# A change to a kernel

A Trainium2 kernel in raw Bass. Each change is traced through the code before it is run; then its result is given, and at the end why.

## The inputs

From the reference program:

~~~python
D_MODEL = 1024
BATCH = 1
SEQ = 256
DEPTH = 2
GRID_W = 64
CTX_LEN = 256
CHUNK = 128
Q_BLOCK = 128
ROPE_THETA = 10000.0
EPS = 1e-6
A_GROUPS = 4
A_GROUP_DIM = 128
A_WIDTH = A_GROUPS * A_GROUP_DIM
B_HEADS = 4
B_KV_HEADS = 2
B_HEAD_DIM = 128
B_Q_WIDTH = B_HEADS * B_HEAD_DIM
B_KV_WIDTH = B_KV_HEADS * B_HEAD_DIM
AB_IN_WIDTH = 2 * A_WIDTH + B_Q_WIDTH + 2 * B_KV_WIDTH
AB_OUT_WIDTH = A_WIDTH + B_Q_WIDTH
C_HEADS = 8
C_Q_RANK = 384
C_KV_RANK = 256
C_NOPE = 128
C_ROPE = 64
C_V = 128
D_FF = 2816
N_EXPERTS = 8
TOP_K = 2
D_FF_EXPERT = 3584
kernel_name = 'hybrid_gmlp_gqa_mla_moe_diffusion_trunk'
_drawn_inputs = setup_inputs
def setup_inputs(seed: int = 0) -> dict:
    key = jax.random.key(seed)
    keys = iter(jax.random.split(key, 40))
    f32 = jnp.float32
    def normal(shape, scale):
        return jax.random.normal(next(keys), shape, f32) * scale
    def gain(shape):
        return 1.0 + normal(shape, 0.02)
    ne = (DEPTH + 1) // 2
    no = DEPTH // 2
    return {
        'x': normal((BATCH, SEQ, D_MODEL), 1.0),
        'c': normal((BATCH, D_MODEL), 1.0),
        'ctx': normal((BATCH, CTX_LEN, D_MODEL), 1.0),
        'c_ctx': normal((D_MODEL,), 1.0),
        'ada_w': normal((DEPTH, D_MODEL, 6 * D_MODEL), 0.5 * D_MODEL ** -0.5),
        'ada_b': normal((DEPTH, 6 * D_MODEL), 0.02),
        'g_pre_mix': gain((DEPTH, D_MODEL)),
        'g_post_mix': gain((DEPTH, D_MODEL)),
        'g_pre_ffn': gain((DEPTH, D_MODEL)),
        'g_post_ffn': gain((DEPTH, D_MODEL)),
        'ab_w_in': normal((ne, D_MODEL, AB_IN_WIDTH), D_MODEL ** -0.5),
        'a_norm_g': gain((ne, A_WIDTH)),
        'a_ws': normal((ne, A_GROUPS, CHUNK, CHUNK), CHUNK ** -0.5),
        'a_bs': normal((ne, A_GROUPS, CHUNK), 0.02),
        'b_qnorm_g': gain((ne, B_HEAD_DIM)),
        'b_knorm_g': gain((ne, B_HEAD_DIM)),
        'ab_w_out': normal((ne, AB_OUT_WIDTH, D_MODEL), AB_OUT_WIDTH ** -0.5),
        'ffn_w_in': normal((ne, D_MODEL, 2 * D_FF), D_MODEL ** -0.5),
        'ffn_w_out': normal((ne, D_FF, D_MODEL), D_FF ** -0.5),
        'mla_w_dq': normal((no, D_MODEL, C_Q_RANK), D_MODEL ** -0.5),
        'mla_qnorm_g': gain((no, C_Q_RANK)),
        'mla_w_uq': normal((no, C_Q_RANK, C_HEADS * (C_NOPE + C_ROPE)), C_Q_RANK ** -0.5),
        'mla_w_dkv': normal((no, D_MODEL, C_KV_RANK + C_ROPE), D_MODEL ** -0.5),
        'mla_kvnorm_g': gain((no, C_KV_RANK)),
        'mla_w_ukv': normal((no, C_KV_RANK, C_HEADS * (C_NOPE + C_V)), C_KV_RANK ** -0.5),
        'mla_w_o': normal((no, C_HEADS * C_V, D_MODEL), (C_HEADS * C_V) ** -0.5),
        'moe_router': normal((no, D_MODEL, N_EXPERTS), D_MODEL ** -0.5),
        'moe_w_in': normal((no, N_EXPERTS, D_MODEL, 2 * D_FF_EXPERT), D_MODEL ** -0.5),
        'moe_w_out': normal((no, N_EXPERTS, D_FF_EXPERT, D_MODEL), D_FF_EXPERT ** -0.5),
    }
def setup_inputs(seed=0):
    import zlib
    import numpy as np
    out = dict(_drawn_inputs(seed))
    spreads = {}
    factors = {'g_pre_mix': 2.855,
     'g_post_mix': 2.866,
     'g_post_ffn': 5.996,
     'a_norm_g': 3.491,
     'a_bs': 3.044,
     'b_qnorm_g': 8.0,
     'b_knorm_g': 7.067,
     'mla_qnorm_g': 6.852,
     'mla_kvnorm_g': 3.679}
    for name, (base, spread) in spreads.items():
        noise = np.random.default_rng([zlib.crc32(name.encode()), seed]).standard_normal(out[name].shape)
        drawn = base * np.exp(spread * noise) if base else spread * noise
        out[name] = jnp.asarray(drawn.astype(out[name].dtype))
    for name, factor in factors.items():
        out[name] = (out[name] * factor).astype(out[name].dtype)
    return out
~~~

## The kernel

This version passes the check below. Parts that the changes do not touch are left out, as marked.

~~~python
from contextlib import ExitStack
import numpy as np
import concourse.bass as bass
from concourse import mybir
ALU = mybir.AluOpType
ACT = mybir.ActivationFunctionType
AXX = mybir.AxisListType.X
F32 = mybir.dt.float32
F32R = mybir.dt.float32r
BF16 = mybir.dt.bfloat16
I32 = mybir.dt.int32
U32 = mybir.dt.uint32
P = 128
D = 1024
KD = D // P
SEQ = 256
CTX = 256
NTOK = SEQ + CTX
NB = NTOK // P
LB = SEQ // P
GRID_W = 64
EPS = 1e-6
HD = 128
CROPE = 64
CQ, CKV = 384, 256
# ... lines 26 to 28 left out
UNIT = 2048
RAW = 6
SPL = 3
# ... lines 32 to 34 left out
N_ADA = 0
N_ABIN = N_ADA + 2 * 24
N_ABOUT = N_ABIN + 8
N_FIN = N_ABOUT + 4
N_FOUT = N_FIN + 22
N_MLA = N_FOUT + 11
N_MOE = N_MLA + 13
C_ID, C_TRI, C_IOTA = 0, 128, 256
C_CB, C_SB = 512, 768
C_CC, C_SC = 1024, 1152
C_SEL, C_BC, C_EPS, C_I8 = 1280, 1282, 1538, 1539
C_N = 1552
def constants():
# ... lines 48 to 52 left out
    row, col = (tok // GRID_W).astype(np.float32), (tok % GRID_W).astype(np.float32)
# ... lines 54 to 71 left out
def trunk(nc, x, c, ctx, c_ctx, ada_w, ada_b, g_pre_mix, g_post_mix, g_pre_ffn, g_post_ffn,
# ... lines 73 to 76 left out
    with es:
        def sb(name, shape, dt=F32):
            return es.enter_context(nc.sbuf_tensor(name, shape, dt))
        def sem(name):
            return es.enter_context(nc.semaphore(name))
        raw = [sb(f"raw{i}", [P, UNIT]) for i in range(RAW)]
        high = [sb(f"high{i}", [P, UNIT], F32R) for i in range(SPL)]
        low = [sb(f"low{i}", [P, UNIT], F32R) for i in range(SPL)]
        X = sb("X", [P, NB, D])
        ah = sb("ah", [P, KD * NTOK], F32R)
        al = sb("al", [P, KD * NTOK], F32R)
        tmp = sb("tmp", [P, 2 * 512])
        K = sb("K", [P, C_N])
        mixc = sb("mixc", [P, 1280])
        vec = sb("vec", [P, 64])
        modc = sb("modc", [P, 2, 2, 2, KD, 2])
        scol = sb("scol", [P, 2, 2, KD, 2])
        sc = sb("sc", [P, 160])
# ... lines 95 to 97 left out
        work = sb("work", [P, 11 * 1024])
        PS = es.enter_context(nc.psum_tensor("PS", [P, 8, 512], F32))
        gg_dram = nc.dram_tensor("gg_scratch", [6, P, D], F32).ap()
        ident = K[:, C_ID:C_ID + P]
        xn = work[:, 0:NB * D].rearrange("p (b d) -> p b d", b=NB)
        raw_loaded = [sem(f"raw_loaded{i}") for i in range(RAW)]
        high_made = sem("high_made")
        low_made = [sem(f"low_made{i}") for i in range(SPL)]
        unit_used = sem("unit_used")
        def load_unit(sp, n, src, it=0):
            if n >= RAW:
                m = makers(n)
                sp.wait_ge(low_made[n % SPL], m * ((n - RAW) // SPL + 1) + it * (2 * m))
            dst = raw[n % RAW][:, 0:src.shape[1] * src.shape[2]].rearrange("p (a n) -> p a n", a=src.shape[1])
            sp.dma_start(dst, src).then_inc(raw_loaded[n % RAW], 16)
        def split_high(act, n, it=0, width=UNIT):
            act.wait_ge(raw_loaded[n % RAW], 16 * (n // RAW + 1) + it * 16)
            if n >= SPL:
                act.wait_ge(unit_used, n - SPL + 1 + it * 6)
            act.activation(high[n % SPL][:, 0:width], raw[n % RAW][:, 0:width], ACT.Copy).then_inc(high_made, 1)
        def makers(n):
            return 2 if n % SPL == SPL - 1 else 1
        def split_low(eng, n, it, c0, c1):
            eng.wait_ge(high_made, n + 1 + it * 6)
            eng.tensor_tensor(low[n % SPL][:, c0:c1], raw[n % RAW][:, c0:c1],
                              high[n % SPL][:, c0:c1].bitcast(F32), ALU.subtract).then_inc(low_made[n % SPL], 1)
        def vector_low(dve, n, it=0, width=UNIT):
            split_low(dve, n, it, 0 if makers(n) == 1 else width // 2, width)
        def pool_low(pool, n, it=0, width=UNIT):
            split_low(pool, n, it, 0, width // 2)
        def unit_ready(pe, n, it=0):
            m = makers(n)
            pe.wait_ge(low_made[n % SPL], m * (n // SPL + 1) + it * (2 * m))
# ... lines 131 to 136 left out
        ahk = ah[:, :].rearrange("p (k t) -> p k t", k=KD)
        alk = al[:, :].rearrange("p (k t) -> p k t", k=KD)
# ... lines 139 to 161 left out
        hh = work[:, 6144:7168].rearrange("p (a n) -> p a n", a=2)
        yg = work[:, 7168:8192]
        SEL = work[:, 8192:8448].rearrange("p (b n) -> p b n", b=2)
        SELT = work[:, 8448:8704]
        RT = work[:, 8704:8768].rearrange("p (k n) -> p k n", k=KD)
        rs = work[:, 8768:9024]
        tab = work[:, 9024:9024 + 6 * (NE + 1)].rearrange("p (t b e) -> p t b e", t=3, b=LB)
        zero16 = work[:, 9216:9472].bitcast(BF16)
        anb, qgb, kgb = mixc[:, 0:512], mixc[:, 512:640], mixc[:, 640:768]
        wsT = mixc[:, 768:1280].rearrange("p (g i) -> p g i", g=4)
        XC = X[:, 2:4, :].rearrange("p b d -> p (b d)")
        sgf = tmp[:, :].rearrange("p (a n) -> p a n", a=2)
        fh = ah[:, 0:2048].rearrange("p (a t) -> p a t", a=4)
        fl = al[:, 0:2048].rearrange("p (a t) -> p a t", a=4)
        cqh, cql = (t[:, 0:768].rearrange("p (k t) -> p k t", k=3) for t in (ah, al))
        ckh, ckl = (t[:, 768:1792].rearrange("p (k t) -> p k t", k=2) for t in (ah, al))
        och, ocl = (t[:, 2048:4096].rearrange("p (k t) -> p k t", k=8) for t in (ah, al))
        xgh, xgl = (t[:, 0:1024].rearrange("p (k t) -> p k t", k=KD) for t in (ah, al))
        hth, htl = (t[:, 1024:2048].rearrange("p (a t) -> p a t", a=2) for t in (ah, al))
        s = {}
        for name in """consts_loaded pack_loaded x_loaded bias_loaded mixc_loaded gpost_loaded gg_loaded gg_stored0 gg_stored1
                rt_loaded out_stored
                pack_turned vec_ready silu_ready act_high act_ready rows_copied cols_done cols_ready
                gate_done gate_made ws_turned ws_ready dve_step
                gelu_made q_copied kv_copied gn_ms gn_root vn_ready mix_done gated cat_turned
                cat_high cat_low qk_turned qk_ready qn_ready kn_ready
                g_done u_done silu_made hid_made fd_high fd_ready
                c_copied c_turned c_scaled c_high c_ready kr_ready kr_turned kr_copied
                qr_done qr_copied qr_ready qr_turned qr_moved qn_done qn_moved kv_done kv_moved
# ... lines 191 to 222 stand in the diff
            dve.wait_ge(s["squared"], squares[2 * i] + nb)
            dve.tensor_scalar(sc[:, MS:MS + nb], sc[:, SS:SS + nb], 1.0 / D, EPS, ALU.mult, ALU.add).then_inc(s["mean_made"], 1)
# ... lines 225 to 269 stand in the diff
            dve.tensor_scalar(sc[:, MS:MS + nb], sc[:, SS:SS + nb], 1.0 / D, EPS, ALU.mult, ALU.add).then_inc(s["mean_made"], 1)
            dve.wait_ge(s["root_made"], 2 * i + 1 + 1)
# ... lines 272 to 281 stand in the diff
        PT = [[work[:, 6144:7168], work[:, 7168:8192]], [tmp[:, :], mixc[:, 0:1024]]]
        qrT = XC[:, 1024:2048].rearrange("p (h t) -> p h t", h=4)
        ATT = [dict(n=16, scale=HD ** -0.5), dict(n=16, scale=(HD + CROPE) ** -0.5)]
        MX, NBI, SUM, REC = 16, 32, 48, 64
        def att_keys(a, i):
            return (0, NTOK) if a == 1 or i < 8 else (SEQ, CTX)
        def att_pe(pe, a):
            m = att[a]
            n = ATT[a]["n"]
            def scores(i):
# ... lines 292 to 295 left out
                if a == 0:
                    h, t0 = (i // 2) % 4, (SEQ if i >= 8 else 0) + (i % 2) * P
# ... lines 298 to 303 left out
            def turn(i):
# ... lines 305 to 311 left out
                last.then_inc(m["turned"], 1)
            def values(h):
                k0, nk = att_keys(a, 2 * h)
                pe.wait_ge(m["pt"], 2 * h + 2)
                if h >= 2:
                    pe.wait_ge(m["low"], h - 1)
# ... lines 318 to 334 left out
        def att_act(act, a):
            m = att[a]
            n = ATT[a]["n"]
            def exp(i):
                nk = att_keys(a, i)[1]
                act.wait_ge(m["bias"], i + 1)
                if i >= 2:
                    act.wait_ge(m["turned"], i - 1)
                act.activation(PB[a][:, (i % 2) * 512:(i % 2) * 512 + nk], PS[:, i % 2, 0:nk], ACT.Exp,
                               bias=sc[:, NBI + i:NBI + i + 1], scale=ATT[a]["scale"],
                               accum_out=sc[:, SUM + i:SUM + i + 1]).then_inc(m["exp"], 1)
            def copy(i):
                nk = att_keys(a, i)[1]
                h = i // 2
                act.wait_ge(m["turned"], i + 1)
# ... lines 350 to 352 left out
                act.activation(pt[:, 0:nk // P, (i % 2) * P:(i % 2 + 1) * P],
                               PS[:, 2 + i % 2, 0:nk].rearrange("p (k q) -> p k q", q=P), ACT.Copy).then_inc(m["pt"], 1)
            def upper(h):
                act.wait_ge(m["o"], h + 1)
                act.activation(att_out(a, h, (ahk, och)), PS[:, 4 + h % 2, 0:256], ACT.Copy).then_inc(m["high"], 1)
# ... lines 358 to 364 left out
        def att_dve(dve, a, link):
            m = att[a]
            n = ATT[a]["n"]
            def peak(i):
# ... lines 369 to 371 left out
                dve.tensor_scalar(sc[:, NBI + i:NBI + i + 1], sc[:, MX + i:MX + i + 1], -ATT[a]["scale"], None,
                                  ALU.mult).then_inc(m["bias"], 1)
            def norm(i):
# ... lines 375 to 378 left out
                dve.tensor_scalar(p, p, sc[:, REC + i:REC + i + 1], None, ALU.mult).then_inc(m["p"], 1)
            def lower(h):
                dve.wait_ge(m["high"], h + 1)
                dve.tensor_tensor(att_out(a, h, (alk, ocl)), PS[:, 4 + h % 2, 0:256],
                                  att_out(a, h, (ahk, och)).bitcast(F32), ALU.subtract).then_inc(m["low"], 1)
# ... lines 384 to 398 left out
        MLA_W = [4 * CQ] * 2 + [4 * (CKV + CROPE)] * 2 + [1536] * 3 + [2048] * 2 + [2048] * 4
# ... lines 400 to 414 left out
        def _(sp):
            sp.dma_start(K[:, :], consts).then_inc(s["consts_loaded"], 16)
            pk = tmp[:, 0:P]
            for r, n, src in ((0, 8, c[0].rearrange("(k p) -> k p", p=P)), (8, 8, c_ctx.rearrange("(k p) -> k p", p=P)),
# ... lines 419 to 422 left out
                sp.dma_start(pk[r:r + n, :], src).then_inc(s["pack_loaded"], 16)
# ... lines 424 to 443 left out
            for j in range(9, 11):
                fin_pair(N_FIN + 2 * j, 0, j * 256)
            for j in range(11):
                load_unit(sp, N_FOUT + j, fout[:, 2 * j:2 * j + 2, :])
            for j in range(13):
                load_unit(sp, N_MLA + j, mla_src(j))
            def visit(v, e):
                wi, wo_ = rows_of(moe_w_in[0, e]), rows_of(moe_w_out[0, e])
                def up(n, it, col):
                    for j in range(4):
                        load_unit(sp, n + j, wi[:, 4 * (j % 2):4 * (j % 2) + 4, bass.ds(col + (j // 2) * D_FFE, FCH)], it)
                def down(n, it, blk):
                    for j in range(2):
                        load_unit(sp, n + j, wo_[:, bass.ds(blk + 2 * j, 2), :], it)
                up(U0, v * NCH, 0)
                with sp.Fori(0, 3) as i:
# ... lines 460 to 463 left out
            with sp.Fori(0, NE) as e:
                visit(e, e)
            sp.wait_ge(s["route_ready"], 1)
            with sp.Fori(0, NE) as e:
                n = sp.value_load(cnt[0:1, bass.ds(e, 1)], min_val=0, max_val=SEQ)
                with sp.If(n > P):
                    visit(e + NV, e)
                with sp.Else():
                    for j in range(6):
                        r = (N_MOE + j) % RAW
# ... lines 474 to 480 stand in the diff
        def _(pool):
            assert N_ADA == 0
            pool_low(pool, 2)
            pool_low(pool, 5)
# ... lines 485 to 499 stand in the diff
                    pool_low(pool, first, e * NCH + i)
                    pool_low(pool, first + 3, e * NCH + i)
            pool.wait_ge(s["route_ready"], 1)
            with pool.Fori(0, NE) as e:
                n = pool.value_load(cnt[0:1, bass.ds(e, 1)], min_val=0, max_val=SEQ)
                with pool.If(n > P):
                    with pool.Fori(0, NCH) as i:
                        pool_low(pool, first, (e + NV) * NCH + i)
                        pool_low(pool, first + 3, (e + NV) * NCH + i)
# ... lines 509 to 514 stand in the diff
                act.dma_start(X[:, 2 * b:2 * b + 2, :], src.rearrange("(b p) d -> p b d", p=P)).then_inc(s["x_loaded"], 16)
            for q in range(3):
                act.dma_start(modrows[32 * q + 4:32 * q + 5, :].rearrange("p (l a n) -> p l a n", l=2, n=512),
                              ada_b.rearrange("l (a q n) -> q l a n", q=3, n=512)[q:q + 1]).then_inc(s["bias_loaded"], 16)
            for j, g in enumerate((g_post_mix, g_post_ffn)):
                for l in range(2):
                    act.dma_start(gpost[:, 2 * j + l, :], g[l].partition_broadcast(P)).then_inc(s["gpost_loaded"], 16)
# ... lines 522 to 524 left out
            act.dma_start(work[:, 10240:10752].rearrange("p (g i) -> p g i", g=4),
# ... lines 526 to 529 left out
            act.activation(act4[:, :, 0:2], sil[:, :, :].rearrange("p s k -> p k s"), ACT.Copy).then_inc(s["act_high"], 1)
# ... lines 531 to 535 left out
            for n in range(N_ABIN, N_ABIN + 3):
# ... lines 537 to 541 left out
            for ch in range(4):
                for j in range(3 if ch == 0 else 2 * ch + 3, min(2 * ch + 5, 8)):
                    split_high(act, N_ABIN + j)
                act.wait_ge(unit_used, N_ABIN + 2 * ch + 2)
                for b in range(NB):
# ... lines 547 to 549 left out
                    else:
                        act.activation((Q, KV)[ch - 2][:, b, :], src, ACT.Copy).then_inc(s[("q_copied", "kv_copied")[ch - 2]], 1)
                if ch >= 2:
                    act.wait_ge(s["gn_ms"], ch - 1)
                    act.activation(sc[:, 96:112], sc[:, 96:112], ACT.Sqrt).then_inc(s["gn_root"], 1)
            for g in range(4):
                act.wait_ge(s["cat_turned"], g + 1)
                act.activation(ahk[:, g, :], PS[:, 2 + g % 2, :], ACT.Copy).then_inc(s["cat_high"], 1)
            for n in range(N_ABOUT, N_ABOUT + 3):
                split_high(act, n)
            for h in range(6):
                if h == 4:
                    act.wait_ge(s["gn_ms"], 3)
                    act.activation(sc[:, 96:104], sc[:, 96:104], ACT.Sqrt).then_inc(s["gn_root"], 1)
                act.wait_ge(s["qk_turned"], h + 1)
                act.activation(qT[:, h, :] if h < 4 else kT[:, h - 4, :], PS[:, 6 + h % 2, :], ACT.Copy).then_inc(s["qk_ready"], 1)
# ... lines 566 to 573 left out
            def ffn_silu(f0, it):
                if f0 % 2 == 0:
                    act.wait_ge(s["g_done"], f0 // 2 + 1 + it * 3)
                else:
                    act.wait_ge(unit_used, N_FIN + f0 + it * 6)
# ... lines 579 to 591 left out
            act.wait_ge(unit_used, N_FIN + 22)
            def hidden_high(f):
                act.wait_ge(s["hid_made"], f + 1)
                act.activation(fh[:, f % 4, :], HID[:, f, :], ACT.Copy).then_inc(s["fd_high"], 1)
# ... lines 596 to 608 left out
            act.wait_ge(unit_used, N_MLA + 2)
            for b in range(2):
                act.activation(cqn[:, b, :], PS[:, b, 0:CQ], ACT.Copy).then_inc(s["c_copied"], 1)
            act.wait_ge(unit_used, N_MLA + 4)
            for b in range(NB):
                act.activation(ckvn[:, b, :], PS[:, 2 + b, 0:CKV], ACT.Copy).then_inc(s["c_copied"], 1)
                act.activation(kr2[:, b, 0:CROPE], PS[:, 2 + b, CKV:CKV + CROPE], ACT.Copy).then_inc(s["c_copied"], 1)
# ... lines 616 to 618 left out
            act.activation(sc[:, 96:102], sc[:, 96:102], ACT.Sqrt).then_inc(s["gn_root"], 1)
            for k in range(5):
                act.wait_ge(s["c_scaled"], k + 1)
                dst = cqh[:, k, :] if k < 3 else ckh[:, k - 3, :]
                act.activation(dst, tmp[:, (k % 2) * 512:(k % 2) * 512 + (256 if k < 3 else 512)], ACT.Copy).then_inc(s["c_high"], 1)
            act.wait_ge(s["kr_turned"], 1)
            act.activation(krT, PS[:, 7, :], ACT.Copy).then_inc(s["kr_copied"], 1)
            for b in range(2):
                act.wait_ge(s["qr_done"], b + 1)
                act.activation(qrt[:, b, :], PS[:, b, :], ACT.Copy).then_inc(s["qr_copied"], 1)
            for h in range(8):
                act.wait_ge(*((s["qn_done"], h + 1) if h < 7 else (unit_used, N_MLA + 7)))
                act.activation(qnT[:, h, :], PS[:, 2 + h % 4, 0:256], ACT.Copy).then_inc(s["qn_moved"], 1)
            for n in range(N_MLA + 7, N_MLA + 9):
                split_high(act, n, 0, MLA_W[n - N_MLA])
            for p in range(4):
                act.wait_ge(s["qr_turned"], p + 1)
                act.activation(qrT[:, p, :], PS[:, 6 + p % 2, 0:256], ACT.Copy).then_inc(s["qr_moved"], 1)
            for j in range(16):
                act.wait_ge(*((s["kv_done"], j + 1) if j < 15 else (unit_used, N_MLA + 9)))
                dst = knT[:, j, :] if j < 8 else V1[:, (j - 8) // 2, ((j - 8) % 2) * 512:((j - 8) % 2 + 1) * 512]
                act.activation(dst, PS[:, j % 6, :], ACT.Copy).then_inc(s["kv_moved"], 1)
            for n in range(N_MLA + 9, N_MLA + 12):
                split_high(act, n)
            att_act(act, 1)
            act.wait_ge(att[1]["o"], 8)
            act.dma_start(GGm, gg_dram[4]).then_inc(s["gg_loaded"], 16)
            split_high(act, N_MLA + 12)
# ... lines 647 to 653 stand in the diff
            def tokens(g, hf):
                act.wait_ge(s["xg_scaled"], g * 2 + hf + 1)
                act.activation(xgh[:, 4 * hf:4 * hf + 4, :].rearrange("p k t -> p (k t)"),
                               tmp[:, hf * 512:(hf + 1) * 512], ACT.Copy).then_inc(s["xg_high"], 1)
            def visit(v, chained):
                split_high(act, U0 + 3, v * NCH)
                silu(U0 + 2, v * NCH, 0)
                def body(n, it, par):
                    for j in range(3):
                        split_high(act, n + j, it)
                    turned(it + (n - UC) // 6 + 1, 1 - par)
# ... lines 665 to 676 left out
                turned(v * NCH + NCH, 0)
# ... lines 678 to 683 left out
            def turned(count, par):
                act.wait_ge(s["ht_done"], count)
                act.activation(hth[:, par, :], PS[:, 4, :], ACT.Copy).then_inc(s["ht_high"], 1)
# ... lines 687 to 696 left out
            with act.Fori(0, NE) as e:
                n = act.value_load(cnt[0:1, bass.ds(e, 1)], min_val=0, max_val=SEQ)
# ... lines 699 to 705 left out
                with act.Else():
                    act.wait_ge(high_made, N_MOE + v * VISIT)
# ... lines 708 to 711 left out
            res_act(act, 3, lambda b: ACC[:, b, :], (s["acc_made"], 2 * NE + 2))
        @block.vector
        def _(dve):
            class Link:
                n = 0
                def __call__(self, ins):
# ... lines 718 to 727 stand in the diff
            dve.tensor_copy(vec[:, 0:57], PS[:, 7, 0:57]).then_inc(s["vec_ready"], 1)
            dve.wait_ge(s["act_high"], 1)
            dve.tensor_tensor(act4[:, :, 2:4], sil[:, :, :].rearrange("p s k -> p k s"),
                              act4[:, :, 0:2].bitcast(F32), ALU.subtract).then_inc(s["act_ready"], 1)
            def ada_chunk(q, units, col):
                dve.wait_ge(unit_used, units)
                dve.tensor_copy(modrows[32 * q:32 * q + 4, bass.ds(col, 512)], PS[0:4, q, :]).then_inc(s["rows_copied"], 1)
# ... lines 735 to 744 left out
            for l in range(2):
                for w in range(2):
                    for t in range(2):
                        for kh in range(2):
                            o = 2 * (((l * 2 + w) * 2 + t) * KD + 4 * kh)
                            last = dve.tensor_copy(modc[:, l, w, t, 4 * kh:4 * kh + 4, :].rearrange("p k s -> p (k s)"),
                                                   PS[:, 5 + row(l, 3 * w + t, 4 * kh)[0], o:o + 8])
            last.then_inc(s["cols_ready"], 1)
            dve.wait_ge(s["cols_ready"], 1)
            for l in range(2):
                for w in range(2):
                    g = vec[:, 16 + 16 * w + 8 * l:24 + 16 * w + 8 * l].unsqueeze(2).broadcast_to([P, KD, 2])
# ... lines 757 to 760 left out
            last.then_inc(s["cols_ready"], 1)
            dve.wait_ge(s["gpost_loaded"], 64)
            for i in range(6):
# ... lines 764 to 767 left out
                dve.tensor_tensor(ggmake[:, i % 2, :], ps_rows(i % 2), gpost[:, gp, :], ALU.mult).then_inc(s["gate_made"], 1)
# ... lines 769 to 787 left out
            def mean_squares(v, groups):
# ... lines 789 to 792 left out
                dve.tensor_scalar(sc[:, 96:96 + groups], sc[:, 96:96 + groups], 1.0 / P, EPS, ALU.mult, ALU.add).then_inc(s["gn_ms"], 1)
# ... lines 794 to 803 left out
            dve.tensor_tensor(V, V, anb.unsqueeze(1).broadcast_to([P, NB, 512]), ALU.mult).then_inc(s["vn_ready"], 1)
            dve.wait_ge(s["q_copied"], NB)
# ... lines 806 to 824 left out
            for g in range(4):
                dve.wait_ge(s["cat_high"], g + 1)
                dve.tensor_tensor(alk[:, g, :], PS[:, 2 + g % 2, :], ahk[:, g, :].bitcast(F32), ALU.subtract).then_inc(s["cat_low"], 1)
            dve.wait_ge(s["kv_copied"], NB)
# ... lines 829 to 834 left out
            dve.tensor_scalar(sc[:, 96:104], sc[:, 96:104], 1.0 / P, EPS, ALU.mult, ALU.add).then_inc(s["gn_ms"], 1)
# ... lines 836 to 856 left out
            def ffn_hidden(f0, f, it):
# ... lines 858 to 860 left out
                else:
                    dve.wait_ge(unit_used, N_FIN + f0 + 1 + it * 6)
                dve.tensor_tensor(HID[:, bass.ds(f, 1), :].rearrange("p a t -> p (a t)"), sgf[:, f0 % 2, :],
                                  PS[:, 2 * (f0 % 2) + 1, :], ALU.mult).then_inc(s["hid_made"], 1)
# ... lines 865 to 874 left out
            def hidden_low(f):
                dve.wait_ge(s["fd_high"], f + 1)
                dve.tensor_tensor(fl[:, f % 4, :], HID[:, f, :], fh[:, f % 4, :].bitcast(F32), ALU.subtract).then_inc(s["fd_ready"], 1)
# ... lines 878 to 893 left out
            dve.tensor_scalar(sc[:, 98:102], sc[:, 98:102], 1.0 / CKV, EPS, ALU.mult, ALU.add).then_inc(s["gn_ms"], 1)
# ... lines 895 to 909 left out
            def c_lower(k):
# ... lines 911 to 913 left out
                dve.tensor_tensor(d, tmp[:, (k % 2) * 512:(k % 2) * 512 + w], u.bitcast(F32), ALU.subtract).then_inc(s["c_ready"], 1)
            for k in range(5):
# ... lines 916 to 919 left out
                dve.tensor_scalar(tmp[:, (k % 2) * 512:(k % 2) * 512 + w], PS[:, 6 + k % 2, 0:w], vec[:, 48 + k:49 + k], None,
                                  ALU.mult).then_inc(s["c_scaled"], 1)
# ... lines 922 to 976 left out
            def hidden(count, n, it, par):
                dve.wait_ge(s["esilu_made"], count)
                dve.wait_ge(unit_used, n + it * 6)
                dve.tensor_tensor(hh[:, par, :], sg[:, par, :], PS[:, 2 * par + 1, :], ALU.mult).then_inc(s["h_made"], 1)
            def turned(count, par):
                dve.wait_ge(s["ht_high"], count)
                dve.tensor_tensor(htl[:, par, :], PS[:, 4, :], hth[:, par, :].bitcast(F32), ALU.subtract).then_inc(s["ht_ready"], 1)
# ... lines 984 to 989 left out
            def scaled(g, hf):
# ... lines 991 to 995 left out
            def tokens(g, hf):
                dve.wait_ge(s["xg_high"], g * 2 + hf + 1)
                dve.tensor_tensor(xgl[:, 4 * hf:4 * hf + 4, :].rearrange("p k t -> p (k t)"), tmp[:, hf * 512:(hf + 1) * 512],
                                  xgh[:, 4 * hf:4 * hf + 4, :].rearrange("p k t -> p (k t)").bitcast(F32),
                                  ALU.subtract).then_inc(s["xg_ready"], 1)
            def accumulate(w):
                dve.wait_ge(s["scattered"], w + 2)
                dve.wait_ge(s["acc_made"], w + 2)
                dve.tensor_tensor(ACC.rearrange("p b n -> p (b n)"), ACC.rearrange("p b n -> p (b n)"),
                                  PS[:, 2:6, :].rearrange("p a n -> p (a n)"), ALU.add).then_inc(s["acc_made"], 1)
            def visit(v, e, chained):
# ... lines 1007 to 1034 left out
                dve.wait_ge(unit_used, N_MOE + VISIT + v * VISIT)
                dve.wait_ge(s["selt_copied"], v + 1)
                dve.tensor_scalar(yg, PS[:, 6:8, :].rearrange("p a n -> p (a n)"), gslot, None, ALU.mult).then_inc(s["y_gated"], 1)
# ... lines 1038 to 1074 left out
        def _(pe):
            pe.wait_ge(s["consts_loaded"], 16)
            pe.wait_ge(s["pack_loaded"], 16 * 7)
            pe.transpose(PS[:, 7, 0:57], tmp[0:57, 0:P], K[0:57, C_ID:C_ID + 57]).then_inc(s["pack_turned"], 1)
# ... lines 1079 to 1097 left out
            for l in range(2):
                for w in range(2):
                    for t in range(2):
                        for k in range(KD):
                            q, col = row(l, 3 * w + t, k)
                            o = 2 * (((l * 2 + w) * 2 + t) * KD + k)
                            last = pe.matmul(PS[:, 5 + q, o:o + 2], modrows[32 * q:32 * q + 5, col:col + P],
                                             K[32 * q:32 * q + 5, C_SEL:C_SEL + 2], start=True, stop=True)
            last.then_inc(s["cols_done"], 1)
            for i, (l, part, st) in enumerate(((0, 2, 0), (0, 2, 1), (0, 5, 0), (0, 5, 1), (1, 2, 0), (1, 5, 0))):
                if i >= 2:
                    pe.wait_ge(s["gate_made"], i - 1)
                for hf in range(2):
                    q, col = row(l, part, 4 * hf)
                    last = pe.matmul(PS[:, 2 * (i % 2) + hf, :], K[32 * q:32 * q + 5, C_BC + st * P:C_BC + (st + 1) * P],
                                     modrows[32 * q:32 * q + 5, col:col + 512], start=True, stop=True)
                last.then_inc(s["gate_done"], 1)
            pe.wait_ge(s["mixc_loaded"], 64)
            pe.wait_ge(s["cols_ready"], 1)
            for g in range(4):
                last = pe.transpose(PS[:, 6, g * P:(g + 1) * P], work[:, 10240 + g * P:10240 + (g + 1) * P], ident)
            last.then_inc(s["ws_turned"], 1)
# ... lines 1120 to 1126 stand in the diff
                    unit_ready(pe, u)
                    wh, wl = halves(u, 4)
                    for b in range(NB):
                        if kh == 0 and ch >= 2:
                            pe.wait_ge(s["gelu_made"], (ch - 2) * NB + b + 1)
                        for k in range(4):
                            kk = 4 * kh + k
                            last = product(pe, PS[:, (ch % 2) * 4 + b, :], ahk[:, kk, b * P:(b + 1) * P],
                                           alk[:, kk, b * P:(b + 1) * P], wh[:, k, :], wl[:, k, :],
                                           kk == 0, kk == KD - 1)
                    last.then_inc(unit_used, 1)
            pe.wait_ge(s["vn_ready"], 1)
            pe.wait_ge(s["q_copied"], NB)
            for b in range(NB):
# ... lines 1141 to 1146 left out
            pe.wait_ge(s["gated"], NB)
            for g in range(4):
                if g >= 2:
                    pe.wait_ge(s["cat_low"], g - 1)
                for b in range(NB):
                    last = pe.transpose(PS[:, 2 + g % 2, b * P:(b + 1) * P], U[:, b, g * P:(g + 1) * P], ident)
                last.then_inc(s["cat_turned"], 1)
            pe.wait_ge(s["qn_ready"], 1)
            pe.wait_ge(s["kv_copied"], NB)
            for h in range(6):
# ... lines 1157 to 1160 left out
                for b in range(NB):
                    t = Q[:, b, h * P:(h + 1) * P] if h < 4 else KV[:, b, (h - 4) * P:(h - 3) * P]
                    last = pe.transpose(PS[:, 6 + h % 2, b * P:(b + 1) * P], t, ident)
# ... lines 1164 to 1167 left out
            pe.wait_ge(att[0]["low"], 8)
            for j in range(4):
                u = N_ABOUT + j
                unit_ready(pe, u)
                wh, wl = halves(u, 2)
                for b in range(NB):
                    for k in range(2):
                        kk = 2 * j + k
                        for hf in range(2):
# ... lines 1177 to 1185 stand in the diff
                    for gu in range(2):
                        if j == 0:
                            unit_ready(pe, n + gu, it)
                        if gu == 0 and f >= 2:
                            pe.wait_ge(s["hid_made"], f - 1 + it * 6)
                        wh, wl = (t[:, :, j * P:(j + 1) * P] for t in halves(n + gu, KD))
                        for k in range(KD):
                            last = product(pe, PS[:, 2 * (f % 2) + gu, :], wh[:, k, :], wl[:, k, :], ahk[:, k, :], alk[:, k, :],
                                           k == 0, k == KD - 1)
                        last.then_inc(s[("g_done", "u_done")[gu]] if j == 0 else unit_used, 1)
            for j in range(3):
                ffn_pair(2 * j, N_FIN + 2 * j, 0)
            with pe.Fori(0, 2) as i:
                for j in range(3):
                    ffn_pair(6 + 2 * j, N_FIN + 6 + 2 * j, i)
            for j in range(9, 11):
                ffn_pair(2 * j, N_FIN + 2 * j, 0)
            pe.wait_ge(s["hid_made"], 22)
            for d in range(11):
                u = N_FOUT + d
                unit_ready(pe, u)
                wh, wl = halves(u, 2)
                for k in range(2):
                    f = 2 * d + k
                    pe.wait_ge(s["fd_ready"], f + 1)
                    for b in range(NB):
                        for hf in range(2):
# ... lines 1213 to 1221 stand in the diff
                wh, wl = halves(u, 4, MLA_W[j])
                w = CQ if j < 2 else CKV + CROPE
                for b in range(LB if j < 2 else NB):
                    for k in range(4):
                        kk = 4 * (j % 2) + k
                        last = product(pe, PS[:, b if j < 2 else 2 + b, 0:w], ahk[:, kk, b * P:(b + 1) * P],
                                       alk[:, kk, b * P:(b + 1) * P], wh[:, k, :], wl[:, k, :], kk == 0, kk == KD - 1)
# ... lines 1229 to 1231 left out
            for k in range(5):
                if k >= 2:
                    pe.wait_ge(s["c_scaled"], k - 1)
                for b in range(LB if k < 3 else NB):
                    t = cqn[:, b, k * P:(k + 1) * P] if k < 3 else ckvn[:, b, (k - 3) * P:(k - 2) * P]
                    last = pe.transpose(PS[:, 6 + k % 2, b * P:(b + 1) * P], t, ident)
                last.then_inc(s["c_turned"], 1)
            pe.wait_ge(s["c_scaled"], 4)
            for b in range(NB):
                last = pe.transpose(PS[:, 7, b * P:(b + 1) * P], kr2[:, b, :], ident)
            last.then_inc(s["kr_turned"], 1)
            for j in range(3):
                unit_ready(pe, N_MLA + 4 + j)
            pe.wait_ge(s["c_ready"], 3)
            uq = [[t.rearrange("p a (h d) -> p (a h) d", h=8) for t in halves(N_MLA + 4 + k, 1, 1536)] for k in range(3)]
            for b in range(LB):
# ... lines 1248 to 1261 left out
            pe.wait_ge(s["qr_ready"], LB)
# ... lines 1263 to 1272 left out
            ukv = [[t.rearrange("p a (h d) -> p (a h) d", h=8) for t in halves(N_MLA + 7 + k, 1)] for k in range(2)]
# ... lines 1274 to 1290 left out
            pe.wait_ge(att[1]["low"], 8)
            for j in range(4):
                u = N_MLA + 9 + j
                unit_ready(pe, u)
                wh, wl = halves(u, 2)
                for b in range(LB):
                    for k in range(2):
                        kk = 2 * j + k
                        for hf in range(2):
# ... lines 1300 to 1308 stand in the diff
                    for t in (ahk, alk):
                        last = pe.matmul(PS[:, 0, 8 * b:8 * b + 8], t[:, k, b * P:(b + 1) * P].bitcast(F32), RT[:, k, :],
                                         start=(k == 0 and t is ahk), stop=(k == KD - 1 and t is alk))
            last.then_inc(s["logits_done"], 1)
            pe.wait_ge(s["mask_made"], 1)
            mk = [tab[:, 1, b, 0:NE] for b in range(LB)]
            ones = rs[:, 64:192]
            tri = K[:, C_TRI:C_TRI + P]
# ... lines 1317 to 1322 left out
            def turn(count, par):
                pe.wait_ge(s["h_made"], count)
                for j in range(4):
                    last = pe.transpose(PS[:, 4, j * P:(j + 1) * P], hh[:, par, j * P:(j + 1) * P], ident)
# ... lines 1327 to 1399 left out
            with pe.Fori(0, NE) as e:
# ... lines 1401 to 1405 left out
                with pe.Else():
                    pe.wait_ge(unit_used, N_MOE + v * VISIT)
# ... lines 1408 to 1428 left out
~~~

## The check

Each version is built for the chip and then run in the instruction-level simulator with its race detector on. The run must end, and the outputs must be finite and agree with the reference within bounds. A version can fail by a data race, a semaphore race, a deadlock, NaN or inf, wrong values, a read of memory that it has not written, or a refusal by the build. The simulator fills memory that was never written with NaN and refuses most reads of bytes that still belong to an earlier tile.

## Change 1, to the kernel above

~~~diff
--- before.py
+++ after.py
@@ -191,32 +191,67 @@
                 logits_done route1 route_exp mask_made pos_done route_ready
                 sel_made gathered selt_done xg_scaled xg_high xg_ready selt_copied
                 esilu_made h_made ht_done ht_high ht_ready y_gated scattered acc_made
-                resid_done squared mean_made root_made""".split():
+                resid_done resid_pool y_scaled y_done squared mean_made root_made""".split():
             s[name] = sem(name)
         PRE = [(NB, 0, 0), (NB, 0, 1), (NB, 1, 0), (LB, 1, 1)]
-        pre = [{n: sem(f"pre{i}_{n}") for n in "xn turned scaled high low".split()} for i in range(4)]
+        pre = [{n: sem(f"pre{i}_{n}") for n in "xn turned scaled act_scaled high low pool_low".split()} for i in range(4)]
         RES = [(NB, 0), (NB, 2), (LB, 4), (LB, 5)]
         squares = [0]
         for i in range(4):
             squares += [squares[-1] + PRE[i][0], squares[-1] + PRE[i][0] + RES[i][0]]
         att = [{n: sem(f"att{i}_{n}") for n in "scored bias exp p turned pt o high low".split()} for i in range(2)]
         SS, MS, RSTD = 0, 4, 8
+        junk = ah[:, 3072:4096]
+        SCR = [tmp[:, 0:512], tmp[:, 512:1024], work[:, 6144:6656], work[:, 6656:7168]]
+        OLD = [0, 2, 4, 5]
+        RDONE = [0, 2, 4, 5]
+        YDONE = [0, 3, 6]
+        def x_ready(eng, i, b):
+            eng.wait_ge(s["resid_done" if b % 2 else "resid_pool"], OLD[i - 1] + b // 2 + 1)
+        def act_warm(act, col):
+            act.activation(sc[:, col:col + 1], K[:, C_EPS:C_EPS + 1], ACT.Sqrt)
         def pre_act(act, i):
+            nb, layer, place = PRE[i]
+            m = pre[i]
+            if i == 0:
+                act_warm(act, 155)
+                act.wait_ge(s["x_loaded"], 32)
+            for b in range(nb):
+                if i:
+                    x_ready(act, i, b)
+                if b:
+                    act.wait_ge(s["squared"], squares[2 * i] + b)
+                act.activation(junk, X[:, b, :], ACT.Square, accum_out=sc[:, SS + b:SS + b + 1]).then_inc(s["squared"], 1)
+            act.wait_ge(s["mean_made"], 2 * i + 1)
+            act.activation(sc[:, MS:MS + nb], sc[:, MS:MS + nb], ACT.Sqrt).then_inc(s["root_made"], 1)
+            def upper(k):
+                act.wait_ge(m["scaled"], k + 1)
+                if nb > LB:
+                    act.wait_ge(m["act_scaled"], k + 1)
+                act.activation(ahk[:, k, 0:nb * P], SCR[k % 4][:, 0:nb * P], ACT.Copy).then_inc(m["high"], 1)
+            if i == 0:
+                act.wait_ge(s["cols_ready"], 2)
+            for k in range(KD):
+                if nb > LB:
+                    act.wait_ge(m["turned"], k + 1)
+                    if k >= 4:
+                        low_ready(act, i, k - 4)
+                    act.activation(SCR[k % 4][:, SEQ:], PS[:, k, SEQ:], ACT.Identity,
+                                   bias=modc[:, layer, place, 0, k, 1:2], scale=scol[:, layer, place, k, 1:2]).then_inc(m["act_scaled"], 1)
+                if k:
+                    upper(k - 1)
+            upper(KD - 1)
+        def low_ready(eng, i, k):
+            eng.wait_ge(pre[i]["pool_low" if k % 2 else "low"], k // 2 + 1)
+        def pre_low(eng, i, k):
             nb = PRE[i][0]
             m = pre[i]
-            if i == 0:
-                act.wait_ge(s["x_loaded"], 32)
-            else:
-                act.wait_ge(s["resid_done"], [0, 4, 8, 10][i])
-            for b in range(nb):
-                if b:
-                    act.wait_ge(s["squared"], squares[2 * i] + b)
-                act.activation(tmp[:, :], X[:, b, :], ACT.Square, accum_out=sc[:, SS + b:SS + b + 1]).then_inc(s["squared"], 1)
-            act.wait_ge(s["mean_made"], 2 * i + 1)
-            act.activation(sc[:, MS:MS + nb], sc[:, MS:MS + nb], ACT.Sqrt).then_inc(s["root_made"], 1)
-            for k in range(KD):
-                act.wait_ge(m["scaled"], k + 1)
-                act.activation(ahk[:, k, 0:nb * P], tmp[:, (k % 2) * 512:(k % 2) * 512 + nb * P], ACT.Copy).then_inc(m["high"], 1)
+            eng.wait_ge(m["high"], k + 1)
+            eng.tensor_tensor(alk[:, k, 0:nb * P], SCR[k % 4][:, 0:nb * P],
+                              ahk[:, k, 0:nb * P].bitcast(F32), ALU.subtract).then_inc(m["pool_low" if k % 2 else "low"], 1)
+        def pre_pool(pool, i):
+            for k in range(1, KD, 2):
+                pre_low(pool, i, k)
         def pre_dve(dve, i, link):
             nb, layer, place = PRE[i]
             m = pre[i]
@@ -225,45 +260,48 @@
             dve.wait_ge(s["root_made"], 2 * i + 1)
             link(dve.reciprocal(sc[:, RSTD:RSTD + nb], sc[:, MS:MS + nb]))
             for b in range(nb):
+                if i:
+                    x_ready(dve, i, b)
                 dve.tensor_scalar(xn[:, b, :], X[:, b, :], sc[:, RSTD + b:RSTD + b + 1], None, ALU.mult).then_inc(m["xn"], 1)
-            def lower(k):
-                dve.wait_ge(m["high"], k + 1)
-                dve.tensor_tensor(alk[:, k, 0:nb * P], tmp[:, (k % 2) * 512:(k % 2) * 512 + nb * P],
-                                  ahk[:, k, 0:nb * P].bitcast(F32), ALU.subtract).then_inc(m["low"], 1)
             if i == 0:
                 dve.wait_ge(s["cols_ready"], 2)
             for k in range(KD):
                 dve.wait_ge(m["turned"], k + 1)
-                if k >= 2:
-                    dve.wait_ge(m["low"], k - 1)
-                for st in range(nb // LB):
-                    last = dve.tensor_scalar(tmp[:, (k % 2) * 512 + st * SEQ:(k % 2) * 512 + (st + 1) * SEQ],
-                                             PS[:, k % 2, st * SEQ:(st + 1) * SEQ],
-                                             scol[:, layer, place, k, st:st + 1], modc[:, layer, place, 0, k, st:st + 1],
-                                             ALU.mult, ALU.add)
-                last.then_inc(m["scaled"], 1)
-                if k:
-                    lower(k - 1)
-            lower(KD - 1)
+                if k >= 4:
+                    low_ready(dve, i, k - 4)
+                dve.tensor_scalar(SCR[k % 4][:, 0:SEQ], PS[:, k, 0:SEQ], scol[:, layer, place, k, 0:1],
+                                  modc[:, layer, place, 0, k, 0:1], ALU.mult, ALU.add).then_inc(m["scaled"], 1)
+                if k % 2:
+                    pre_low(dve, i, k - 1)
         def pre_pe(pe, i):
             nb = PRE[i][0]
             m = pre[i]
             pe.wait_ge(m["xn"], nb)
             for k in range(KD):
-                if k >= 2:
-                    pe.wait_ge(m["scaled"], k - 1)
                 for b in range(nb):
-                    last = pe.transpose(PS[:, k % 2, b * P:(b + 1) * P], xn[:, b, k * P:(k + 1) * P], ident)
+                    last = pe.transpose(PS[:, k, b * P:(b + 1) * P], xn[:, b, k * P:(k + 1) * P], ident)
                 last.then_inc(m["turned"], 1)
+        def pre_done(pe, i):
+            for k in (KD - 2, KD - 1):
+                low_ready(pe, i, k)
         def res_act(act, i, y, done):
             nb = RES[i][0]
-            act.wait_ge(*done)
+            act_warm(act, 156 + i)
             for b in range(nb):
+                if i == 3 or b == nb - 1:
+                    act.wait_ge(*done)
+                else:
+                    act.wait_ge(s["y_done"], YDONE[i] + b + 1)
                 if b:
                     act.wait_ge(s["squared"], squares[2 * i + 1] + b)
-                act.activation(tmp[:, :], y(b), ACT.Square, accum_out=sc[:, SS + b:SS + b + 1]).then_inc(s["squared"], 1)
+                act.activation(junk, y(b), ACT.Square, accum_out=sc[:, SS + b:SS + b + 1]).then_inc(s["squared"], 1)
             act.wait_ge(s["mean_made"], 2 * i + 1 + 1)
             act.activation(sc[:, MS:MS + nb], sc[:, MS:MS + nb], ACT.Sqrt).then_inc(s["root_made"], 1)
+        YG = [tmp[:, :], work[:, 6144:7168]]
+        def res_pool(pool, i):
+            for b in range(0, RES[i][0], 2):
+                pool.wait_ge(s["y_scaled"], RDONE[i] + b // 2 + 1)
+                pool.tensor_tensor(X[:, b, :], X[:, b, :], YG[0], ALU.add).then_inc(s["resid_pool"], 1)
         def res_dve(dve, i, y, gate, link):
             nb = RES[i][0]
             dve.wait_ge(s["squared"], squares[2 * i + 1] + nb)
@@ -272,10 +310,16 @@
             link(dve.reciprocal(sc[:, RSTD:RSTD + nb], sc[:, MS:MS + nb]))
             dve.wait_ge(s["gg_loaded"], 16 * (i + 1))
             for b in range(nb):
-                link(dve.scalar_tensor_tensor(out=tmp[:, :], in0=y(b), scalar=sc[:, RSTD + b:RSTD + b + 1],
-                                              in1=gate(b), op0=ALU.mult, op1=ALU.mult))
-                dve.tensor_tensor(X[:, b, :], X[:, b, :], tmp[:, :], ALU.add).then_inc(s["resid_done"], 1)
-                link.after_resid()
+                if b >= 2 and b % 2 == 0:
+                    dve.wait_ge(s["resid_pool"], RDONE[i] + b // 2)
+                ins = dve.scalar_tensor_tensor(out=YG[b % 2], in0=y(b), scalar=sc[:, RSTD + b:RSTD + b + 1],
+                                               in1=gate(b), op0=ALU.mult, op1=ALU.mult)
+                if b % 2 == 0:
+                    ins.then_inc(s["y_scaled"], 1)
+                else:
+                    link(ins)
+                    dve.tensor_tensor(X[:, b, :], X[:, b, :], YG[1], ALU.add).then_inc(s["resid_done"], 1)
+                    dve.wait_ge(s["resid_done"], RDONE[i] + b // 2 + 1)
         def ps_rows(b):
             return PS[:, 2 * b:2 * b + 2, :].rearrange("p a n -> p (a n)")
         PB = [work[:, 4096:5120], XC[:, 0:1024]]
@@ -474,7 +518,7 @@
                         sp.wait_ge(raw_loaded[r], 16 * ((N_MOE + j) // RAW) + (e + NV) * (16 * NCH))
                         sp.sem_inc(raw_loaded[r], 16 * NCH)
             for b in range(LB):
-                sp.wait_ge(s["resid_done"], 11 + b)
+                sp.wait_ge(s["resid_done" if b % 2 else "resid_pool"], 6)
                 sp.dma_start(out[0, b * P:(b + 1) * P, :], X[:, b, :]).then_inc(s["out_stored"], 16)
             sp.wait_ge(s["out_stored"], 16 * LB)
         @block.gpsimd
@@ -485,15 +529,27 @@
             with pool.Fori(0, 7) as i:
                 pool_low(pool, 8, i)
                 pool_low(pool, 11, i)
-            for n in range(N_ABIN, N_FIN):
+            def unit(n):
                 if n % SPL == SPL - 1:
-                    pool_low(pool, n)
+                    pool_low(pool, n, 0, MLA_W[n - N_MLA] if N_MLA <= n < N_MOE else UNIT)
+            for n in range(N_ABIN, N_ABIN + 3):
+                unit(n)
+            pre_pool(pool, 0)
+            for n in range(N_ABIN + 3, N_FIN + 3):
+                unit(n)
+            res_pool(pool, 0)
+            pre_pool(pool, 1)
             with pool.Fori(0, 3) as i:
-                pool_low(pool, N_FIN + 2, i)
                 pool_low(pool, N_FIN + 5, i)
-            for n in range(N_FIN + 18, N_MOE):
-                if n % SPL == SPL - 1:
-                    pool_low(pool, n, 0, MLA_W[n - N_MLA] if n >= N_MLA else UNIT)
+                pool_low(pool, N_FIN + 8, i)
+            for n in range(N_FIN + 21, N_MLA + 3):
+                unit(n)
+            res_pool(pool, 1)
+            pre_pool(pool, 2)
+            for n in range(N_MLA + 3, N_MOE):
+                unit(n)
+            res_pool(pool, 2)
+            pre_pool(pool, 3)
             first = next(n for n in range(N_MOE, N_MOE + 3) if n % SPL == SPL - 1)
             with pool.Fori(0, NE) as e:
                 with pool.Fori(0, NCH) as i:
@@ -509,6 +565,7 @@
                 with pool.Else():
                     pool.wait_ge(low_made[SPL - 1], 2 * (first // SPL) + (e + NV) * (4 * NCH))
                     pool.sem_inc(low_made[SPL - 1], 2 * NCH)
+            res_pool(pool, 3)
         @block.scalar
         def _(act):
             for b, src in enumerate((x[0], ctx[0])):
@@ -647,7 +704,7 @@
             res_act(act, 2, ps_rows, (unit_used, N_MLA + 13))
             act.dma_start(RT, moe_router[0].rearrange("(k p) e -> p k e", p=P)).then_inc(s["rt_loaded"], 16)
             pre_act(act, 3)
-            act.wait_ge(s["resid_done"], 10)
+            act.wait_ge(s["resid_done"], 5)
             act.dma_start(GGm, gg_dram[5]).then_inc(s["gg_loaded"], 16)
             act.wait_ge(s["route1"], 1)
             act.activation(rs[:, 32:34], rs[:, 32:34], ACT.Exp).then_inc(s["route_exp"], 1)
@@ -718,10 +775,6 @@
                     ins.then_inc(s["dve_step"], 1)
                     self.n += 1
                     dve.wait_ge(s["dve_step"], self.n)
-                resid = 0
-                def after_resid(self):
-                    self.resid += 1
-                    dve.wait_ge(s["resid_done"], self.resid)
             link = Link()
             dve.wait_ge(s["pack_turned"], 1)
             dve.wait_ge(s["silu_ready"], 1)
@@ -1120,7 +1173,7 @@
             pe.wait_ge(s["gate_made"], 6)
             pre_pe(pe, 0)
             pe.wait_ge(s["ws_ready"], 1)
-            pe.wait_ge(pre[0]["low"], KD)
+            pre_done(pe, 0)
             for ch in range(4):
                 for kh in range(2):
                     u = N_ABIN + 2 * ch + kh
@@ -1177,9 +1230,11 @@
                             last = product(pe, PS[:, 2 * b + hf, :], ahk[:, kk, b * P:(b + 1) * P], alk[:, kk, b * P:(b + 1) * P],
                                            wh[:, k, hf * 512:(hf + 1) * 512], wl[:, k, hf * 512:(hf + 1) * 512],
                                            kk == 0, kk == KD - 1)
+                    if j == 3 and b < NB - 1:
+                        last.then_inc(s["y_done"], 1)
                 last.then_inc(unit_used, 1)
             pre_pe(pe, 1)
-            pe.wait_ge(pre[1]["low"], KD)
+            pre_done(pe, 1)
             def ffn_pair(f0, n, it):
                 for j in range(2):
                     f = f0 + j
@@ -1213,9 +1268,11 @@
                             last = product(pe, PS[:, 2 * b + hf, :], fh[:, f % 4, b * P:(b + 1) * P], fl[:, f % 4, b * P:(b + 1) * P],
                                            wh[:, k, hf * 512:(hf + 1) * 512], wl[:, k, hf * 512:(hf + 1) * 512],
                                            f == 0, f == 21)
+                        if f == 21 and b < NB - 1:
+                            last.then_inc(s["y_done"], 1)
                 last.then_inc(unit_used, 1)
             pre_pe(pe, 2)
-            pe.wait_ge(pre[2]["low"], KD)
+            pre_done(pe, 2)
             for j in range(4):
                 u = N_MLA + j
                 unit_ready(pe, u)
@@ -1300,9 +1357,11 @@
                             last = product(pe, PS[:, 2 * b + hf, :], och[:, kk, b * P:(b + 1) * P], ocl[:, kk, b * P:(b + 1) * P],
                                            wh[:, k, hf * 512:(hf + 1) * 512], wl[:, k, hf * 512:(hf + 1) * 512],
                                            kk == 0, kk == KD - 1)
+                    if j == 3 and b < LB - 1:
+                        last.then_inc(s["y_done"], 1)
                 last.then_inc(unit_used, 1)
             pre_pe(pe, 3)
-            pe.wait_ge(pre[3]["low"], KD)
+            pre_done(pe, 3)
             pe.wait_ge(s["rt_loaded"], 16)
             for b in range(LB):
                 for k in range(KD):
~~~

### Trace

1. The diff, in order.
   - Semaphores: adds `resid_pool`, `y_scaled`, `y_done`, and per-pre `act_scaled`, `pool_low`.
   - Buffers: adds `junk = ah[:, 3072:4096]` and four scratch slots `SCR` (two in `tmp`, two in `work[:, 6144:7168]`).
   - `pre_act`: squares go to `junk`. ACT scales columns 256 to 511 of bank k. Upper halves come from `SCR[k % 4]`.
   - `pre_low` / `pre_pool`: odd k goes to gpsimd, even k to vector.
   - `pre_dve`: scales columns 0 to 255 of bank k only.
   - `pre_pe`: transposes into bank k (0 to 7) and no longer waits on `scaled`.
   - `res_act`: squares block b into `junk` as soon as `y_done` allows.
   - `res_pool` / `res_dve`: even blocks are added on gpsimd, odd ones on vector.
   - sync output waits, the gpsimd unit order and the ACT `resid_done` wait of 5 change, and `after_resid` goes.
   - PE: increments `y_done` after each early block of the last output-projection unit, and calls `pre_done`.

2. Semaphore counts. `RES` has 4, 4, 2, 2 blocks, so `resid_done` and `resid_pool` each end at 2, 4, 5, 6, which fits `RDONE = [0, 2, 4, 5]`. In `x_ready`, i=1 b=3 waits `resid_done >= 2`; i=3 b=0 waits `resid_pool >= OLD[2]+0+1 = 5`. The output waits 6 on each. `y_done` gains 3, 3 and 1 for i = 0, 1, 2, so `YDONE = [0, 3, 6]` is right. `squared` keeps its table. All counts agree.

3. Can the four-slot ring stall? ACT at k=1 runs `upper(0)`, giving `high` 1. DVE at k=1 runs `pre_low(0)`, giving `low` 1. ACT at k=4 waits for `low >= 1`, which is met. ACT at k=5 waits for `pool_low >= 1`: gpsimd's `pre_low(1)` needs `high >= 2`, made at ACT's k=2. DVE at k=3 needs `high >= 3`, made by ACT at k=3 before its k=4 wait. At k=7, `low_ready(3)` needs `pool_low` 2 from `high` 4, made at ACT k=4. The last trip is DVE `pre_low(6)` with `high` 7 and gpsimd k=7 with `high` 8 from `upper(7)`. No cycle appears.

4. Residual on two engines. `YG[0]` is `tmp`; DVE writes it at b=0, gpsimd reads after `y_scaled`. At b=2 DVE waits `resid_pool >= RDONE[i] + 1`, so the overwrite follows the read. `YG[1]` is `work[:, 6144:7168]`; `link(ins)` orders write before add, and the following `resid_done` wait orders the next write. Gpsimd touches only SBUF here, so its lack of a PSUM port does not matter. The gpsimd unit lists cover 50, 53, 56, 59 and 62; then in the loop from 65 and 68 with step 6; then 83 to 95; then up to 104. With `N_FIN = 60` and `N_MLA = 93`, each n with n % 3 == 2 occurs once.

5. Two engines on one bank in `pre_act` and `pre_dve`. PE does `last.then_inc(m["turned"], 1)`. DVE then waits `turned >= k+1` and reads `PS[:, k, 0:SEQ]`. ACT waits for the same value and reads `PS[:, k, SEQ:]`. Both halves lie in bank k, all 128 partitions. Is there an order between the two reads? For k < 4 neither engine waits on the other's read of that k: `act_scaled` is waited on only by ACT itself and DVE's `scaled` only by `upper`, after ACT's read. The Trainium skill, on PSUM, states that two different engines reading one bank and quadrant at once collide, disjoint columns included. That is an open bank conflict with i=0, 1 and 2. Whether the simulator counts read against read is not shown.

6. Bank 6 at i=0. PE transposes the ws blocks into `PS[:, 6, ...]` and increments `ws_turned`, then waits `gate_made >= 6` and calls `pre_pe`, which now writes bank 6 at k=6. The `ws_ready` wait stands only after `pre_pe`. The copy out of bank 6 is in left-out lines; if it precedes `xn` on the vector queue the `xn` wait may cover it. This stays undecided.

7. Reuse of the other banks. For i >= 1, `pre_pe` waits `xn >= nb`, and each `xn` follows `x_ready`, which follows the reads of y for that block. After `pre_done`, k=6 and k=7 low halves imply `high`, `scaled` and `act_scaled` of all k, so the next matmuls may overwrite the banks. That closes.

8. `junk` in `res_act`. It is `ah` columns 3072 to 4095. Who reads those columns when ACT writes them? Take i=2, where every line is printed: `split_high(act, N_MLA + 12)`, then `res_act(act, 2, ps_rows, (unit_used, N_MLA + 13))`. There nb = 2, so b=0 takes the branch `act.wait_ge(s["y_done"], YDONE[i] + b + 1)`, value 7.

9. PE side of i=2: in unit j=3, b=0 runs kk = 6, 7, and `if j == 3 and b < LB - 1: last.then_inc(s["y_done"], 1)` raises `y_done` to 7. PE then goes on to b=1 with `och[:, kk, b * P:(b + 1) * P]`. `och` is `ah[:, 2048:4096]` as 8 rows of 256, so kk=6, b=1 is columns 2048+1536+128 = 3712 to 3839, and kk=7, b=1 is 3968 to 4095. Both lie inside `junk`.

10. Does a line hold ACT back? The `unit_used` wait for N_MLA+13 applies only when `b == nb - 1`. The preceding split waits for `unit_used` N_MLA+10, earlier than this unit. The engines are independent and only semaphores order them. So ACT's Square writes 3072 to 4095 while PE still has to read 3712 to 3839 as the stationary operand. Nothing orders the pair on any schedule.

11. The same at i=0: b=1 to 3 at j=3 read `ahk[:, 6, ...]` and `ahk[:, 7, ...]`, columns 3072 to 4095 altogether, while ACT may start after `y_done >= 1`. A left-out split of N_FIN+2 ahead of `res_act` would close this one. At i=1 `fh` is columns 0 to 2047 and `junk` is clear of it. In `pre_act`, `junk` is written after the residual and before the upper halves on the same engine; PE has finished with `ah` by then.

12. Weighing. Counts, ring and residual hand-off hold. The unordered write of `junk` against PE's reads of `och` is present on every schedule, and the ACT and DVE reads of one bank come earlier as a possible conflict. Overwritten operands would also give wrong values, but the race detector should stop first. The forecast is a data race.

Verdict before the run: it fails with a data race (chance of passing: 4 in 100).

### Result

The version failed with a data race.

~~~text
PsumBankConflict: PSUM bank conflict (core 0): Activation READ(PS) and the earlier DVE READ(PS) both use PSUM bank 0, partitions 0-31, and nothing orders them: the earlier instruction is DVE instruction #111 and engine Activation is only synchronized with DVE instructions through #110.
Prior Instruction I-2470 : DVE TensorScalarPtr wait:S[pre0_turned]>=1 out=[dt.float32@tmp_set:[[1024, 128], [1, 256]]] in=[dt.float32@PS_set:[[4096, 128], [1, 256]], dt.float32@scol_set:[[64, 128], [1, 1]], dt.float32@modc_set:[[128, 128], [1, 1]]] op0=AluOpType.mult reverse0=False op1=AluOpType.add reverse1=False apply_transpose=False is_tensor_scalar_addr=False is_scalar_tensor_tensor=False is_tensor_tensor_scan=False negate_second_output=False  update:S[pre0_scaled]++1
Current Instruction I-1049 : ACT Activation wait:S[pre0_turned]>=1 out=[dt.float32@tmp_set+256:[[1024, 128], [1, 256]]] in=[dt.float32@PS_set+256:[[4096, 128], [1, 256]], dt.float32@modc_set+1:[[128, 128], [1, 1]], dt.float32@scol_set+1:[[64, 128], [1, 1]], 0] func=ActivationFunctionType.Identity  update:S[pre0_act_scaled]++1
~~~

## Trying a fix

Step 5: at bank 0, I-2470 (DVE #111) and I-1049 both wait only for `pre0_turned`; Activation is synchronized through #110. ACT must also wait for `scaled`. Steps 8 to 10's `junk` overwrite is also cured: `res_act` squares into `tmp`, which PE is not reading then.

~~~diff
--- before.py
+++ after.py
@@ -237,4 +237,5 @@
                     if k >= 4:
                         low_ready(act, i, k - 4)
+                    act.wait_ge(m["scaled"], k + 1)
                     act.activation(SCR[k % 4][:, SEQ:], PS[:, k, SEQ:], ACT.Identity,
                                    bias=modc[:, layer, place, 0, k, 1:2], scale=scol[:, layer, place, k, 1:2]).then_inc(m["act_scaled"], 1)
@@ -295,5 +296,5 @@
                 if b:
                     act.wait_ge(s["squared"], squares[2 * i + 1] + b)
-                act.activation(junk, y(b), ACT.Square, accum_out=sc[:, SS + b:SS + b + 1]).then_inc(s["squared"], 1)
+                act.activation(tmp[:, :], y(b), ACT.Square, accum_out=sc[:, SS + b:SS + b + 1]).then_inc(s["squared"], 1)
             act.wait_ge(s["mean_made"], 2 * i + 1 + 1)
             act.activation(sc[:, MS:MS + nb], sc[:, MS:MS + nb], ACT.Sqrt).then_inc(s["root_made"], 1)
~~~

Each ACT read of bank k now follows DVE's read. No cycle arises: DVE raises `scaled` to k+1 before `pre_low(k - 1)` waits for the `high` that ACT makes next. `tmp` is free at `y_done`, and DVE rewrites it only after `squared`. The main risks are the left-out copy from bank 6, which `pre_pe(pe, 0)` may now overwrite, and left-out users of `work[:, 6144:7168]`. A pass is somewhat more likely than not. Chance of passing: 66 in 100.

The patched version passed the check.

The pass confirms both edits together; neither ran alone, and the version was not run on a chip. The `scaled` wait cures the bank conflict. It gives up the overlap of the two reads of one bank, while DVE may still scale bank k+1 as ACT reads bank k at even k. At odd k, `pre_low(k - 1)` already holds DVE until ACT has made `high` k, which ACT does after its read of bank k. For `nb > LB` the `scaled` wait in `upper` is now redundant. That `tmp` is free throughout at i=0 rests partly on left-out lines.

## Why change 1 failed

The rule that decides the case is in the message and in the Trainium skill's PSUM page: two engines may not be in one bank and quadrant unordered, even for reads of disjoint columns. Before the change only DVE read the transposed banks here; ACT read the scaled copy in `tmp` after `scaled`.

A chip would be harmed when the reads overlap in time: that page measures ScalarE-read against VectorE-read as raising `PSUM_COLLISION` with wrong data.

The trace in hindsight. Step 5 found the reported pair, yet step 12 led with the `junk` write instead. Step 12's "come earlier as a possible conflict" is right about the order and too weak about the conflict: no wait separates the two reads of bank k at any k in i=0 to 2, so the conflict is as certain as the other and is met first.

Step 5's doubt whether read against read counts is settled by the message: it does. Steps 8 to 10 recount correctly (`y_done` 7, columns 3712 to 3839 and 3968 to 4095) and show a second missing order. No run reported it, because the first fault stopped the failing version; the patched version lacks it, since `res_act` squares into `tmp[:, :]`.

Step 6 rested on left-out lines; the patched version still writes bank 6 at k=6 before PE's `ws_ready` wait, and the simulator reported nothing. Step 11's i=0 case also rests on a left-out split. Its column range is too wide: blocks 1 to 3 of `ahk[:, 6, ...]` and `ahk[:, 7, ...]` are columns 3200 to 3583 and 3712 to 4095, still inside `junk`.

To carry over. When work on one PSUM tile is split between two engines, list each engine's bank and quadrant and find the wait between them. Neither disjoint columns nor both accesses being reads excuses a shared bank and quadrant.
